# A change to a kernel

A Trainium2 kernel in raw Bass. Each change is traced through the code before it is run; then its result is given, and at the end why.

## The inputs

From the reference program:

~~~python
D_MODEL = 2048
BATCH = 1
SEQ = 256
DEPTH = 1
PLE_DIM = 256
ATTN_HEADS = 8
ATTN_HEAD_DIM = 128
ATTN_WIDTH = ATTN_HEADS * ATTN_HEAD_DIM
MOBA_BLOCK = 256
MOBA_TOPK = 3
MOBA_Q_BLOCK = 128
REL_BUCKETS = 32
REL_MAX_DISTANCE = 128
SSM_D_INNER = D_MODEL
SSM_HEAD_DIM = 64
SSM_HEADS = SSM_D_INNER // SSM_HEAD_DIM
SSM_GROUPS = 4
SSM_STATE = 128
SSM_CONV = 4
SSM_CHUNK = 256
SSM_CONV_DIM = SSM_D_INNER + 2 * SSM_GROUPS * SSM_STATE
SC_WIDTH = D_MODEL // 2
SC_CONV = 3
N_BRANCHES = 3
D_FF = 4 * D_MODEL
IN_PROJ_WIDTH = 3 * ATTN_WIDTH + SSM_D_INNER + SSM_CONV_DIM + SSM_HEADS + 3 * SC_WIDTH + N_BRANCHES * D_MODEL
NORM_EPS = 1e-6
NEG_INF = -1e30
kernel_name = "hybrid_moba_ssd_shortconv_trunk"
_drawn_inputs = setup_inputs
def setup_inputs(seed: int = 0) -> dict:
    key = jax.random.key(seed)
    ks = jax.random.split(key, 32)
    def w(k, fan_in, fan_out):
        return jax.random.normal(k, (DEPTH, fan_in, fan_out), jnp.float32) * fan_in ** -0.5
    def gain(k, width):
        return 1.0 + 0.05 * jax.random.normal(k, (DEPTH, width), jnp.float32)
    u = jax.random.uniform(ks[8], (DEPTH, SSM_HEADS), jnp.float32)
    dt0 = jnp.exp(u * (math.log(0.1) - math.log(0.001)) + math.log(0.001))
    return {
        "x": jax.random.normal(ks[0], (BATCH, SEQ, D_MODEL), jnp.float32),
        "p": jax.random.normal(ks[1], (DEPTH, BATCH, SEQ, PLE_DIM), jnp.float32),
        "rel_bias": 0.5 * jax.random.normal(ks[2], (REL_BUCKETS, ATTN_HEADS), jnp.float32),
        "g_mix_pre": gain(ks[3], D_MODEL),
        "w_in": w(ks[4], D_MODEL, IN_PROJ_WIDTH),
        "ssm_conv_w": jax.random.normal(ks[5], (DEPTH, SSM_CONV, SSM_CONV_DIM), jnp.float32) * SSM_CONV ** -0.5,
        "ssm_conv_b": 0.01 * jax.random.normal(ks[6], (DEPTH, SSM_CONV_DIM), jnp.float32),
        "ssm_dt_bias": dt0 + jnp.log(-jnp.expm1(-dt0)),
        "ssm_a_log": jnp.log(jax.random.uniform(ks[9], (DEPTH, SSM_HEADS), jnp.float32, 1.0, 16.0)),
        "ssm_d": 1.0 + 0.1 * jax.random.normal(ks[10], (DEPTH, SSM_HEADS), jnp.float32),
        "ssm_norm_g": gain(ks[11], SSM_D_INNER),
        "sc_conv_w": jax.random.normal(ks[12], (DEPTH, SC_CONV, SC_WIDTH), jnp.float32) * SC_CONV ** -0.5,
        "w_br_attn": w(ks[13], ATTN_WIDTH, D_MODEL),
        "w_br_ssm": w(ks[14], SSM_D_INNER, D_MODEL),
        "w_br_conv": w(ks[15], SC_WIDTH, D_MODEL),
        "w_out": w(ks[16], D_MODEL, D_MODEL),
        "g_mix_post": gain(ks[17], D_MODEL),
        "g_mlp_pre": gain(ks[18], D_MODEL),
        "w_mlp_up": w(ks[19], D_MODEL, D_FF),
        "w_mlp_down": w(ks[20], D_FF, D_MODEL),
        "g_mlp_post": gain(ks[21], D_MODEL),
        "g_ple_pre": gain(ks[22], D_MODEL),
        "w_ple_gate": w(ks[23], D_MODEL, D_MODEL),
        "w_ple_proj": w(ks[24], PLE_DIM, D_MODEL),
        "g_ple_post": gain(ks[25], D_MODEL),
    }
def setup_inputs(seed=0):
    import zlib
    import numpy as np
    out = dict(_drawn_inputs(seed))
    spreads = {}
    factors = {'ssm_conv_b': 8.0, 'g_ple_pre': 5.77}
    for name, (base, spread) in spreads.items():
        noise = np.random.default_rng([zlib.crc32(name.encode()), seed]).standard_normal(out[name].shape)
        drawn = base * np.exp(spread * noise) if base else spread * noise
        out[name] = __import__('jax').numpy.asarray(drawn.astype(out[name].dtype))
    for name, factor in factors.items():
        out[name] = (out[name] * factor).astype(out[name].dtype)
    return out
~~~

## The kernel

This version passes the check below. Parts that the changes do not touch are left out, as marked.

~~~python
from contextlib import ExitStack
import numpy as np
import concourse.bass as bass
from concourse import mybir
F32 = mybir.dt.float32
F32R = mybir.dt.float32r
ALU = mybir.AluOpType
ACT = mybir.ActivationFunctionType
AX = mybir.AxisListType
ds = bass.ds
P = 128
T = 256
D = 2048
DT = D // P
HEADS, BUCKETS = 8, 32
GROUPS, GROUP_HEADS, HEAD_DIM = 4, 8, 64
SSM_HEADS = GROUPS * GROUP_HEADS
EPS = 1e-6
MASKED = -1e30
CAUSAL = T + P
SLOTS = 4
# ... lines 22 to 47 left out
G_MIX_PRE, G_MLP_PRE, G_PLE_PRE, G_SSM, D_SKIP = (DT * i for i in range(5))
# ... lines 49 to 52 left out
def bucket_starts():
    n = np.arange(T)
    nf = np.maximum(n, 1).astype(np.float32)
    half = BUCKETS // 2
# ... lines 57 to 60 left out
def build(nc, wstream, x_in, x_tok_in, p_in, consts_in, heads_in, rel_in, gains_in, out):
# ... lines 62 to 64 left out
    def place(name, shape, dt=F32, where=None):
        size = 4 * int(np.prod(shape[1:]))
        if where is None:
            where = at[0]
            at[0] += (size + 31) // 32 * 32
        return nc.alloc_sbuf_tensor_at(name, shape, dt, offset=where)
# ... lines 71 to 75 left out
    whi = place("w_hi", [P, SLOTS, 1024], F32R)
    wlo = place("w_lo", [P, SLOTS, 1024], F32R)
# ... lines 78 to 80 left out
    act1 = place("act1", [P, DT, 2, T], F32R)
    w1 = region(16)
    merged = place("merged", [P, 2, D], where=w1)
    y = place("y", [P, 2, D], where=w1)
# ... lines 85 to 97 left out
    gain_mix = place("gain_mix", [P, D], where=w2)
# ... lines 99 to 123 left out
    emb = place("emb", [P, 2, D], where=w3 + 32768)
    gain_mlp = place("gain_mlp", [P, D], where=w3)
    gain_ple = place("gain_ple", [P, D], where=w3 + 8192)
    emb_gain = place("emb_gain", [P, 2, D], where=w3 + 16384)
# ... lines 128 to 131 left out
    rowbuf = place("rowbuf", [P, 2, 512], where=block_region)
# ... lines 133 to 135 left out
    squares = place("squares", [P, 2, 512], where=squares_region)
# ... lines 137 to 139 left out
    dt_raw = place("dt_raw", [SSM_HEADS, T])
    rs = place("rs", [P, T])
    ident = place("ident", [P, P])
    ones = place("ones", [P, P])
    consts = place("consts", [P, CONSTS])
# ... lines 145 to 151 stand in the diff
    scrap = place("scrap", [P, 4])
    rs_col = place("rs_col", [P, 2])
    assert at[0] <= nc.sbuf_usable_end, at[0]
    ctx = ExitStack()
    with ctx:
        def sem(name):
            return ctx.enter_context(nc.semaphore(name))
        ps = ctx.enter_context(nc.psum_tensor("ps", [P, 8, 512], F32))
        pair = [ps[:, 2 * g:2 * g + 2, :] for g in range(2)]
        bank = [ps[:, i, :] for i in range(8)]
        w_loaded = [sem(f"w_loaded{s}") for s in range(SLOTS)]
        hi_ready, lo_ready, unit_done = sem("hi_ready"), sem("lo_ready"), sem("unit_done")
# ... lines 164 to 202 left out
        group_squared, group_summed = sem("group_squared"), sem("group_summed")
        squares_added = sem("squares_added")
        group_var, group_std_ready, group_rs = sem("group_var"), sem("group_std_ready"), sem("group_rs")
        y_normed, y_ssm_hi, y_ssm_lo = sem("y_normed"), sem("y_ssm_hi"), sem("y_ssm_lo")
        p_hi, p_split = sem("p_hi"), sem("p_split")
# ... lines 208 to 216 stand in the diff
            return tensor[:, ds(2 * i, 2)]
        BRANCHES = 8
        NORM_AT = (10, 12, 14, 15)
        UP_COPIES = BLOCK0["gm"] - BRANCHES
        gate = ev.rearrange("p a b t -> p (a b t)").rearrange("p (k n) -> p k n", k=2)
        def m_bank(j, odd):
            return bank[4 + j % 2 * 2 + odd].rearrange("p (a t) -> p a t", a=2)
# ... lines 224 to 230 stand in the diff
                sp.dma_start(xT[:, 4 * i:4 * i + 4, :], x_in[:, 4 * i:4 * i + 4, :]).then_inc(x_loaded[i], 16)
            def load_w(n):
                sp.dma_start(raw[:, n, :], wstream[n]).then_inc(w_loaded[n], 16)
            sp.dma_start(consts[:, 0:DT], consts_in[:, 0:DT]).then_inc(gain_loaded, 16)
            sp.dma_start(xT[:, 0:2, :], x_in[:, 0:2, :]).then_inc(x_begun, 16)
# ... lines 236 to 242 left out
            for n in range(SLOTS, 2 * SLOTS):
                sp.wait_ge(lo_ready, n + 1 - SLOTS)
                sp.dma_start(raw[:, n % SLOTS, :], wstream[n]).then_inc(w_loaded[n % SLOTS], 16)
                if n == SLOTS:
                    load_x(3)
            with sp.Fori(2, UNITS // SLOTS) as it:
                for s in range(SLOTS):
                    sp.wait_ge(lo_ready, it * SLOTS + (s + 1 - SLOTS))
                    sp.dma_start(raw[:, s, :], wstream[ds(it * SLOTS + s, 1)]
                                 .rearrange("o p n -> (o p) n")).then_inc(w_loaded[s], 16)
            for n in range(UNITS // SLOTS * SLOTS, UNITS):
                sp.wait_ge(lo_ready, n + 1 - SLOTS)
                sp.dma_start(raw[:, n % SLOTS, :], wstream[n]).then_inc(w_loaded[n % SLOTS], 16)
            for i, (k, n0, n) in enumerate(OUT_PARTS):
                sp.wait_ge(out_ready, i + 1)
                sp.dma_start(out[:, k, n0:n0 + n], x_tok[:, k, n0:n0 + n]).then_inc(out_stored, 16)
            sp.wait_ge(out_stored, 16 * len(OUT_PARTS))
        @block.scalar
        def _(act):
            def split_hi(e, c):
                s = c % SLOTS
                act.wait_ge(w_loaded[s], e * 4 + 16 * (c // SLOTS + 1))
                if c >= SLOTS or not isinstance(e, int):
                    act.wait_ge(unit_done, e + (c + 1 - SLOTS))
                act.activation(whi[:, s, :], raw[:, s, :], ACT.Copy).then_inc(hi_ready, 1)
# ... lines 268 to 271 left out
            def copy_right(ue, uc, be, bc_):
                g = bc_ % 2
                act.wait_ge(unit_done, ue + (uc + 1))
                if bc_ >= 2 or not isinstance(be, int):
                    act.wait_ge(block_done, be + (bc_ - 1))
                act.activation(right[:, g], pair[g][:, :, T:2 * T], ACT.Copy).then_inc(right_copied, 1)
            def split_normed(j):
                for b in (2 * j, 2 * j + 1):
                    act.wait_ge(normed, b + 1)
                    act.activation(act1[:, 2 * b:2 * b + 2, 0, :], ev[:, b % 2], ACT.Copy)\
                       .then_inc(normed_hi, 1)
            def split_x(first, end):
                for kt in range(first, end):
                    act.activation(act0[:, kt, 0, :], xT[:, kt, :], ACT.Copy,
                                   scale=consts[:, G_MIX_PRE + kt:G_MIX_PRE + kt + 1]).then_inc(x_hi, 1)
            def square_x(j):
                for b in (2 * j, 2 * j + 1):
                    act.activation(x_sq[:, b, :], xT[:, 2 * b:2 * b + 2], ACT.Square).then_inc(x_squared, 1)
            def copy_v(b):
                act.wait_ge(unit_done, 8 * b + 8)
                if b == 0:
                    act.wait_ge(col_inverse, 1)
                for t in range(2):
                    i = act.activation(v_tok[:, t, 512 * b:512 * b + 512], pair[b][:, t, :], ACT.Copy,
                                       scale=rs_col[:, t:t + 1])
                i.then_inc(v_copied, 1)
            def sigmoid_gate(ue, uc, de, done):
                act.wait_ge(unit_done, ue + (uc + 1))
                act.wait_ge(block_done, de + done)
                act.activation(gate, pair[1], ACT.Sigmoid).then_inc(gate_ready, 1)
# ... lines 302 to 308 left out
            act.activation(whi[:, 0, 0:512], raw[:, 0, 0:512], ACT.Copy).then_inc(first_hi, 1)
            act.activation(whi[:, 0, 512:1024], raw[:, 0, 512:1024], ACT.Copy).then_inc(hi_ready, 1)
# ... lines 311 to 316 left out
            for c in range(16):
# ... lines 318 to 323 left out
                if c == 9:
                    act.wait_ge(col_var, 1)
                    act.activation(rs_col[:, :], rs_col[:, :], ACT.Sqrt).then_inc(col_std, 1)
                    act.wait_ge(var_ready, 1)
                    act.activation(rs[:, :], rs[:, :], ACT.Sqrt).then_inc(std_ready, 1)
# ... lines 329 to 346 left out
            with act.Fori(0, 8) as h:
                for c in range(8):
                    step(h * 8, U + c)
                    if c == 1:
                        act.wait_ge(negmax_ready, h + 1)
                        act.activation(att[:, 0:P], att[:, 0:P], ACT.Exp, bias=negmax[:, 0:1],
                                       accum_out=denom[:, 0:1])
                        act.activation(att[:, P:CAUSAL], att[:, P:CAUSAL], ACT.Exp, bias=negmax[:, 1:2],
                                       accum_out=denom[:, 1:2]).then_inc(exp_ready, 1)
# ... lines 356 to 364 left out
            act.wait_ge(unit_done, U + 2)
# ... lines 366 to 395 left out
            def group_std(g):
                act.wait_ge(group_var, g + 1)
                act.activation(rg[:, :], rg[:, :], ACT.Sqrt).then_inc(group_std_ready, 1)
            def segments(g, half, two):
                if two == 0:
                    act.wait_ge(a_rows_loaded[half], g * 16 + 16)
                for i in (2 * two, 2 * two + 1):
# ... lines 403 to 405 left out
                    act.activation(decay[half][:, i, T:CAUSAL], a_rows[:, h, P:T], ACT.Relu,
                                   bias=a_tok[:, 1, ds(g * 8 + h, 1)], scale=-1.0).then_inc(seg_ready[half], 1)
            def decay_exp(g, half):
                act.wait_ge(seg_ready[half], g * 4 + 4)
                act.activation(decay[half][:, :, :], decay[half][:, :, :], ACT.Exp, scale=-1.0)\
                   .then_inc(decay_ready[half], 1)
# ... lines 412 to 414 left out
            def group(g, first=False, last=False):
                for c in range(16):
# ... lines 417 to 441 left out
                    if c == 15:
                        act.wait_ge(y_gated, g + 1)
                        act.activation(group_sq[:, :, :], z[:, :, :], ACT.Square).then_inc(group_squared, 1)
# ... lines 445 to 468 left out
            def post_squares(k, b, src):
# ... lines 470 to 473 left out
                for t in range(2):
                    act.activation(squares[:, t, :], src[:, t, :], ACT.Square,
                                   accum_out=post_parts[:, t, b:b + 1]).then_inc(post_squared, 1)
            def pre_squares(k, j):
# ... lines 478 to 482 left out
                for t in range(2):
                    i = act.activation(squares[:, t, :], x_tok[:, t, 512 * j:512 * j + 512], ACT.Square,
                                       accum_out=pre_parts[:, t, j:j + 1])
                i.then_inc(pre_squared, 1)
            def turned_split(k, j, gain):
                for kt in range(4 * j, 4 * j + 4):
# ... lines 489 to 492 left out
                    act.activation(act1[:, kt, 0, :], turned_tile(kt), ACT.Copy,
                                   scale=consts[:, gain + kt:gain + kt + 1]).then_inc(turned_hi, 1)
            def emb_copy(i):
                act.wait_ge(unit_done, UNIT0[f"emb{i}"] + 1)
                src = ps[:, 6:8, :] if i % 2 else pair[BLOCK0[NEXT[i // 2]] % 2]
                act.activation(emb[:, :, 512 * i:512 * i + 512], src, ACT.Copy).then_inc(emb_copied, 1)
            def turn(k, gain):
                act.wait_ge(post_var, k + 1)
                act.activation(post_rs[:, :], post_rs[:, :], ACT.Sqrt).then_inc(post_std, 1)
                emb_copy(2 * k)
                step(0, UNIT0[f"emb{2 * k}"])
                turned_split(k, 0, gain)
                emb_copy(2 * k + 1)
                step(0, UNIT0[f"emb{2 * k + 1}"])
            U, B = UNIT0["out"], BLOCK0["out"]
            for b in range(4):
# ... lines 509 to 512 left out
                act.wait_ge(unit_done, U + 8 * b + 8)
                post_squares(0, b, pair[(B + b) % 2])
# ... lines 515 to 547 left out
            def gated(b):
                act.wait_ge(unit_done, U + 8 * b + 8)
                if b:
                    act.wait_ge(ple_gained, b)
                for t in range(2):
                    act.activation(gate[:, t, :], pair[(B + b) % 2][:, t, :], ACT.Sigmoid,
                                   scale=pre_rs[:, t:t + 1]).then_inc(ple_gate, 1)
            def squared(b):
                if b:
                    act.wait_ge(ple_squared, 2 * b)
                else:
# ... lines 559 to 566 stand in the diff
                    turned_split(1, c // 2 + 1, G_PLE_PRE)
                if c in (3, 4, 5, 6):
                    pre_squares(1, c - 3)
                if c == 8:
                    act.wait_ge(pre_var, 2)
                    act.activation(pre_rs[:, :], pre_rs[:, :], ACT.Sqrt).then_inc(pre_std, 1)
                if c == 9:
                    act.wait_ge(pre_inverse, 2)
                    gated(0)
                if c == 10:
                    squared(0)
                if c in (16, 24):
# ... lines 579 to 599 stand in the diff
                s = c % SLOTS
                dve.wait_ge(hi_ready, e + (c + 1))
                dve.tensor_tensor(wlo[:, s, :], raw[:, s, :], whi[:, s, :], ALU.subtract)\
                   .then_inc(lo_ready, 1)
            def step(e, c):
# ... lines 605 to 607 left out
            def sum_to(dst, be, bc_, signal, uncopied=0):
                g = bc_ % 2
                dve.wait_ge(right_copied, be + (bc_ + 1 - uncopied))
                dve.tensor_tensor(dst, pair[g][:, :, 0:T], right[:, g], ALU.add).then_inc(signal, 1)
            def column(i):
                return consts[:, ds(i, 1)]
            def norm_x(j):
# ... lines 615 to 623 left out
                for b in (2 * j, 2 * j + 1):
                    dve.wait_ge(normed_hi, b + 1)
                    dve.tensor_tensor(act1[:, 2 * b:2 * b + 2, 1, :], ev[:, b % 2],
                                      act1[:, 2 * b:2 * b + 2, 0, :], ALU.subtract).then_inc(normed_lo, 1)
# ... lines 628 to 633 left out
            def add_squares(first, end):
                for b in range(first, end):
# ... lines 636 to 638 left out
                    dve.tensor_tensor(x_sq[:, 0, :], x_sq[:, 0, :], x_sq[:, b, :], ALU.add).then_inc(x_sq_added, 1)
# ... lines 640 to 643 left out
            dve.tensor_tensor(wlo[:, 0, 0:512], raw[:, 0, 0:512], whi[:, 0, 0:512], ALU.subtract)\
               .then_inc(first_lo, 1)
            dve.wait_ge(hi_ready, 1)
            dve.tensor_tensor(wlo[:, 0, 512:1024], raw[:, 0, 512:1024], whi[:, 0, 512:1024], ALU.subtract)\
# ... lines 648 to 654 left out
            for c in range(16):
# ... lines 656 to 665 left out
                if c == 9:
# ... lines 667 to 672 left out
                    dve.reciprocal(rs_col[:, :], rs_col[:, :]).then_inc(col_inverse, 1)
                if c == 10:
                    dve.wait_ge(std_ready, 1)
                    dve.reciprocal(rs[:, :], rs[:, :]).then_inc(rs_ready, 1)
# ... lines 677 to 693 left out
            with dve.Fori(0, 8) as h:
                for c in range(8):
                    step(h * 8, U + c)
                    if c == 0:
                        dve.wait_ge(scores_done, h + 1)
                        scale = float(P) ** -0.5
# ... lines 700 to 708 left out
                    if c == 2:
                        dve.wait_ge(exp_ready, h + 1)
                        dve.reciprocal(denom[:, :], denom[:, :]).then_inc(denom_inv, 1)
# ... lines 712 to 729 left out
            dve.scalar_tensor_tensor(dt_raw[:, :], bank[2 * (B % 2)][0:SSM_HEADS, 0:T], head_consts[:, 0:1],
                                     right[0:SSM_HEADS, B % 2, 0, :], ALU.add, ALU.add).then_inc(block_done, 1)
            def gate_branch(ue, uc, ge, gates, n, first):
                dve.wait_ge(unit_done, ue + (uc + 1))
                dve.wait_ge(gate_ready, ge + gates)
                if first:
                    dve.tensor_tensor(merged[:, :, n], pair[0], gate, ALU.mult).then_inc(block_done, 1)
                    return
                dve.tensor_tensor(rowbuf[:, :, :], pair[0], gate, ALU.mult).then_inc(branch_gated, 1)
# ... lines 739 to 801 left out
            for c in range(8):
# ... lines 803 to 806 left out
                if c == 1:
                    dve.wait_ge(soft_act, 2)
                    dve.tensor_scalar(s_one[:, :], s_exp[:, :], 1.0, None, ALU.add).then_inc(soft_dve, 1)
                    dve.wait_ge(soft_dve, 2)
                    dve.tensor_scalar(s_dif[:, :], s_one[:, :], -1.0, None, ALU.add).then_inc(soft_dve, 1)
# ... lines 812 to 960 left out
            def post_sums(k):
                dve.wait_ge(post_squared, 8 * k + 8)
                dve.tensor_reduce(post_rs[:, :], post_parts[:, :, :], AX.X, ALU.add).then_inc(post_added, 1)
# ... lines 964 to 966 left out
            def post_root(k):
                dve.wait_ge(post_std, k + 1)
                dve.reciprocal(post_rs[:, :], post_rs[:, :]).then_inc(post_inverse, 1)
# ... lines 970 to 1002 left out
            def pre_chain(k):
                dve.wait_ge(pre_squared, 4 * k + 4)
                dve.tensor_reduce(pre_rs[:, :], pre_parts[:, :, :], AX.X, ALU.add).then_inc(pre_added, 1)
                dve.wait_ge(pre_added, k + 1)
                dve.tensor_scalar(pre_rs[:, :], pre_rs[:, :], 1.0 / D, EPS, ALU.mult, ALU.add).then_inc(pre_var, 1)
# ... lines 1008 to 1024 left out
            def hidden(be, qe, b):
                g = (BLOCK0["mlp"] + b) % 2
                dve.wait_ge(right_copied, qe + (UP_COPIES + b + 1))
                dve.tensor_tensor(ev[:, b % 2], pair[g][:, :, 0:T], right[:, g], ALU.add).then_inc(up_summed, 1)
# ... lines 1029 to 1034 left out
            def down_sums(e, b, first):
                n = slice(512 * b, 512 * b + 512)
                src = pair[(BLOCK0["mlp"] + b) % 2]
                dve.wait_ge(unit_done, e + (UNIT0["mlp"] + 32 + 8 * b + 8))
                for t in range(2):
                    if first:
                        i = dve.tensor_scalar(y[:, t, n], src[:, t, :], pre_rs[:, t:t + 1], None, ALU.mult)
                    else:
                        i = dve.scalar_tensor_tensor(y[:, t, n], src[:, t, :], pre_rs[:, t:t + 1], y[:, t, n],
                                                     ALU.mult, ALU.add)
                i.then_inc(block_done, 1)
            def post_gain(b, dst):
                n = slice(512 * b, 512 * b + 512)
# ... lines 1048 to 1050 left out
            def quarter(e, be, qe, first=False, last_=False):
# ... lines 1052 to 1058 left out
                for b in range(2 * first, 8):
                    for c in range(4):
                        step(e, U + 4 * b + c)
                        if first and b == 4:
                            if c == 0:
                                pre_chain(0)
                            if c == 1:
                                dve.wait_ge(pre_var, 1)
                                dve.reciprocal(pre_rs[:, :], pre_rs[:, :]).then_inc(pre_inverse, 1)
# ... lines 1068 to 1077 left out
                if last_:
                    post_gain(3, rowbuf[:, :, :])
# ... lines 1080 to 1087 left out
            def gated(b):
                n = slice(512 * b, 512 * b + 512)
                for t in range(2):
                    dve.wait_ge(ple_gate, 2 * b + t + 1)
                    if b:
                        dve.wait_ge(ple_squared, 2 * b)
                    dve.tensor_tensor(rowbuf[:, t, :], gate[:, t, :], emb[:, t, n], ALU.mult).then_inc(ple_gated, 1)
                dve.wait_ge(emb_scaled, b + 1)
                dve.tensor_tensor(emb_gain[:, :, n], gate, emb_gain[:, :, n], ALU.mult).then_inc(ple_gained, 1)
            dve.wait_ge(emb_copied, 4)
            for c in range(32):
# ... lines 1099 to 1101 left out
                    pre_chain(1)
                if c == 8:
                    dve.wait_ge(pre_std, 1)
                    dve.reciprocal(pre_rs[:, :], pre_rs[:, :]).then_inc(pre_inverse, 1)
                if c == 9:
                    gated(0)
                if c in (15, 23):
                    gated(c // 8)
# ... lines 1110 to 1127 stand in the diff
                    if k == t:
                        at_ = slice(n0, n0 + w)
                        dve.scalar_tensor_tensor(x_tok[:, k, at_], emb_gain[:, k, at_], ple_rs[:, k:k + 1],
                                                 x_tok[:, k, at_], ALU.mult, ALU.add).then_inc(out_ready, 1)
        @block.gpsimd
        def _(pool):
            pool.memset(ones[:, :], 1.0).then_inc(made, 1)
            pool.memset(ident[:, :], 0.0).then_inc(ident_made, 1)
            pool.wait_ge(ident_made, 1)
            pool.affine_select(out=ident[:, :], in_=ident[:, :], compare_op=ALU.not_equal, fill=1.0, base=0,
# ... lines 1138 to 1147 left out
            pool.wait_ge(unit_done, 8)
            pool.dma_start(pT[:, :, :], p_in).then_inc(p_loaded, 16)
            pool.dma_start(bias_rows.ap()[:, 0, :], bias_row[:, :]).then_inc(bias_stored, 16)
            for i in range(7):
                n = 1 << i
                pool.wait_ge(bias_stored, 16 * (i + 1))
                pool.wait_ge(unit_done, 8 + 3 * (i + 1))
                pool.dma_start(bias_rows.ap()[:, n:2 * n, :], bias_rows.ap()[:, 0:n, :]).then_inc(bias_stored, 16)
            pool.wait_ge(bias_stored, 16 * 8)
            for h in range(HEADS):
                pool.wait_ge(unit_done, 32 + h)
# ... lines 1159 to 1170 left out
            for i in range(4):
                pool.wait_ge(normed, 8)
                pool.wait_ge(unit_done, UNIT0["ga"] + 8 * i)
                n = slice(1024 * (i % 2), 1024 * (i % 2) + 1024)
# ... lines 1175 to 1186 left out
            def load_rows(first, half):
                pool.dma_start(a_rows[:, 4 * half:4 * half + 4, :],
                               rows[ds(first + 4 * half, 4), :].partition_broadcast(P))\
                    .then_inc(a_rows_loaded[half], 16)
            load_rows(0, 0)
            load_rows(0, 1)
            with pool.Fori(0, GROUPS - 1) as g:
                for half in range(2):
                    pool.wait_ge(seg_ready[half], g * 4 + 4)
                    load_rows(g * 8 + 8, half)
            pool.wait_ge(unit_done, UNIT0["out"])
            pool.dma_start(gain_mix[:, :], gains_in[0].partition_broadcast(P)).then_inc(mix_gain_loaded, 16)
            for i, (tile, after) in enumerate(((gain_mlp, 16), (gain_ple, 24))):
                pool.wait_ge(unit_done, UNIT0["mlp"] + after)
                pool.dma_start(tile[:, :], gains_in[i + 1].partition_broadcast(P)).then_inc(gains_loaded, 16)
            pool.wait_ge(gains_loaded, 32)
            for b in range(4):
                n = slice(512 * b, 512 * b + 512)
                pool.wait_ge(unit_done, UNIT0["mlp"] + 40 if b < 2 else UNIT0["ple"] + 10)
                pool.wait_ge(emb_copied, b + 1)
# ... lines 1207 to 1212 stand in the diff
                s, g = c % SLOTS, bc_ % 2
                place = place or (lambda i, t: i * 256 + t * P)
                if first and (bc_ >= 2 or not isinstance(be, int)):
                    pe.wait_ge(block_done, be + (bc_ - 1))
                for i, kt in enumerate(kts):
# ... lines 1218 to 1220 left out
                    for t in range(tiles):
                        at_ = place(i, t)
                        pe.matmul(bank[2 * g + t], whi[:, s, at_:at_ + P], a.rearrange("p a t -> p (a t)"),
                                  start=first and i == 0, stop=False)
                    for t in range(tiles):
                        at_ = place(i, t)
                        mm = pe.matmul(bank[2 * g + t][:, T:2 * T], wlo[:, s, at_:at_ + P], a[:, 0, :],
                                       start=False, stop=last and i == len(kts) - 1)
                return mm
            def rows_unit(e, c, acts, kt, into, first, last, split=None, raw_x=False, tiles=(0, 1)):
                s = c % SLOTS
                pe.wait_ge(lo_ready, e + (c + 1))
                for i in range(2):
                    if split is not None:
                        pe.wait_ge(turned_lo, split + kt + i + 1)
                    if raw_x:
                        pe.wait_ge(x_lo, kt + i + 1)
                    for t in tiles:
                        out_ = into[:, t, :]
                        hi = acts[:, kt + i, 0, t * P:t * P + P]
                        lo = acts[:, kt + i, 1, t * P:t * P + P]
                        n = slice(512 * i, 512 * i + 512)
                        pe.matmul(out_, hi, whi[:, s, n], start=first and i == 0, stop=False)
                        pe.matmul(out_, hi, wlo[:, s, n], start=False, stop=False)
                        mm = pe.matmul(out_, lo, whi[:, s, n], start=False, stop=last and i == 1)
                if 1 in tiles:
                    mm.then_inc(unit_done, 1)
                elif last:
                    mm.then_inc(tile_done, 1)
            def rows_block(e, c, acts, be, bc_):
                pe.wait_ge(block_done, be + (bc_ - 1))
                for j in range(8):
                    rows_unit(e, c + j, acts, 2 * j, pair[bc_ % 2], j == 0, j == 7)
            def unit(e, c, act_of, j, be, bc_, n=BLOCK, split=None):
                pe.wait_ge(lo_ready, e + (c + 1))
                products(e, c, act_of, range(4 * j, 4 * j + 4), be, bc_, j == 0, j == n - 1, split=split)\
                    .then_inc(unit_done, 1)
# ... lines 1258 to 1260 left out
            for i in range(16):
                pe.matmul(bank[6][:, 0:P], ones[:, :], ones[:, :], start=True, stop=True)
            def highs(c, kt, n):
                pe.wait_ge(x_hi, kt + 1)
                for t in range(2):
                    pe.matmul(pair[0][:, t, :], act0[:, kt, 0, t * P:t * P + P], whi[:, c % SLOTS, n],
                              start=kt == 0, stop=False)
                pe.wait_ge(x_lo, kt + 1)
                for t in range(2):
                    pe.matmul(pair[0][:, t, :], act0[:, kt, 1, t * P:t * P + P], whi[:, c % SLOTS, n],
                              start=False, stop=False)
            def lows(c, kt, n):
                for t in range(2):
                    mm = pe.matmul(pair[0][:, t, :], act0[:, kt, 0, t * P:t * P + P], wlo[:, c % SLOTS, n],
# ... lines 1275 to 1284 left out
            lows(0, 1, halves[1]).then_inc(unit_done, 1)
            for c in range(1, 6):
# ... lines 1287 to 1290 left out
                for i in range(2):
                    mm = lows(c, 2 * c + i, halves[i])
                mm.then_inc(unit_done, 1)
# ... lines 1294 to 1314 left out
            with pe.Fori(0, 8) as h:
                for c in range(8):
# ... lines 1317 to 1323 left out
                    if c == 3:
                        pe.wait_ge(probs_ready, h + 1)
                        for k in range(3):
                            mm = pe.transpose(bank[6][:, k * P:k * P + P], att[:, k * P:k * P + P], ident[:, :])
                        mm.then_inc(probsT_done, 1)
# ... lines 1329 to 1335 left out
            for j in range(2):
                pe.wait_ge(lo_ready, U + j + 1)
                products(0, U + j, of(act1), range(8 * j, 8 * j + 8), 0, B, j == 0, j == 1, tiles=1,
                         place=lambda i, t: i * P).then_inc(unit_done, 1)
# ... lines 1340 to 1357 left out
            for c in range(8):
# ... lines 1359 to 1365 left out
                if c == 5:
                    pe.wait_ge(a_ready, 1)
                    pe.wait_ge(cb_masked, GROUPS)
                    for i, src in enumerate((dtv, a_cum)):
                        for k in range(2):
                            mm = pe.transpose(bank[4][:, 64 * i + 32 * k:64 * i + 32 * k + 32],
                                              src[:, k * P:k * P + P], ident[0:SSM_HEADS, 0:SSM_HEADS])
                    mm.then_inc(tok_done, 1)
# ... lines 1374 to 1379 left out
            def group(g, first=False, last=False):
                for c in range(16):
# ... lines 1382 to 1389 left out
                    if c == 8:
                        pe.wait_ge(xs_ready, g + 1)
                        for k in range(2):
                            for t in range(4):
                                mm = pe.transpose(bank[4 + k][:, t * P:t * P + P], xs[:, t, k * P:k * P + P],
                                                  ident[:, :])
                        mm.then_inc(xsT_done, 1)
                    for half in range(2 if c == 12 else 0):
                        pe.wait_ge(xdt_ready, g + 1)
                        pe.wait_ge(mix_ready[half], g + 1)
                        for i0 in (0, 2):
# ... lines 1401 to 1406 left out
                            for h, y, i in heads:
                                mm = pe.matmul(y[:, P:T], xdt[:, 1, h * HEAD_DIM:(h + 1) * HEAD_DIM],
                                               decay[half][:, i, T:CAUSAL], start=False, stop=True)
                        mm.then_inc(y_done, 1)
# ... lines 1411 to 1414 left out
            def turn_merged(j):
# ... lines 1416 to 1418 left out
                for odd in range(2):
                    for a in range(2):
                        for t in range(2):
                            kt = 4 * j + 2 * a + odd
                            mm = pe.transpose(m_bank(j, odd)[:, a, t * P:t * P + P],
                                              merged[:, t, kt * P:kt * P + P], ident[:, :])
                    mm.then_inc(m_turned, 1)
# ... lines 1426 to 1442 left out
            for b in range(4):
# ... lines 1444 to 1446 left out
                for j in range(8):
                    if b == 0 and j % 2 == 0:
                        pe.wait_ge(m_lo, j + 2)
                    rows_unit(0, U + 8 * b + j, act3, 2 * j, pair[(B + b) % 2], j == 0, j == 7)
                    if b == 0 and j == 2:
                        turn_merged(3)
            def turn_chunk(k, j):
# ... lines 1454 to 1458 left out
                for odd in range(2):
                    for kt in (4 * j + odd, 4 * j + odd + 2):
                        for t in range(2):
                            mm = pe.transpose(turned_tile(kt)[:, t * P:t * P + P],
                                              x_tok[:, t, kt * P:kt * P + P], ident[:, :])
                    mm.then_inc(turned, 1)
            def turn(k):
# ... lines 1466 to 1470 left out
                rows_unit(0, UNIT0[f"emb{2 * k}"], p_act, 0, pair[B % 2], True, True)
                rows_unit(0, UNIT0[f"emb{2 * k + 1}"], p_act, 0, ps[:, 6:8, :], True, True)
# ... lines 1473 to 1481 left out
            def ups(e, c, be, bc_, n):
                for i in range(n):
                    for j in range(4):
                        unit(e, c + 4 * i + j, of(act1), j, be, bc_ + i)
# ... lines 1486 to 1488 left out
            for c in range(8):
                unit(0, U + c, of(act1), c // 2, 0, B + c % 2, split=0)
# ... lines 1491 to 1500 left out
            for c in range(28):
                if c in (0, 8):
                    pe.wait_ge(block_done, B + c // 8 - 1)
                if c in (16, 24):
                    pe.wait_ge(ple_gate, 2 * (c // 8) - 2)
                rows_unit(0, U + c, act1, 2 * (c % 8), pair[(B + c // 8) % 2], c % 8 == 0, c % 8 == 7,
                          split=16 if c < 8 else None)
                turn_on(1, c)
            for t in range(2):
                for c in range(28, 32):
                    rows_unit(0, U + c, act1, 2 * (c % 8), pair[(B + 3) % 2], False, c == 31, tiles=(t,))
def _blocks(w, c0, c1):
    k = w.shape[0]
    a = w[:, c0:c1].reshape(k // 512, 4, P, (c1 - c0) // 256, 256)
    return a.transpose(3, 0, 2, 1, 4).reshape((c1 - c0) // 256, k // 512, P, 1024)
def _rows(w):
    k, n = w.shape
    return w.reshape(k // 256, 2, P, n // 512, 512).transpose(3, 0, 2, 1, 4).reshape(-1, P, 1024)
def _in_turns(blocks):
# ... lines 1520 to 1523 left out
def kernel(**inputs):
# ... lines 1525 to 1537 left out
    put(_blocks(w, XBC + D, DTC))
    dt = np.concatenate([w[:, DTC:SB], np.zeros((D, P - SSM_HEADS), w.dtype)], axis=1)
    put(dt.reshape(2, 8, P, P).transpose(0, 2, 1, 3))
    for g0, branch in ((G, a["w_br_attn"][0]), (G + 2 * D, a["w_br_conv"][0])):
        gates, branches = _rows(w[:, g0:g0 + D]), _rows(branch)
# ... lines 1543 to 1545 left out
    xsb, zb = _blocks(w, XBC, XBC + D), _blocks(w, Z, XBC)
    gates, branches = _rows(w[:, G + D:G + 2 * D]), _rows(a["w_br_ssm"][0])
# ... lines 1548 to 1555 left out
    emb = _rows(a["w_ple_proj"][0])
    put(_rows(a["w_out"][0]))
    put(emb[:2])
    up, down = a["w_mlp_up"][0], a["w_mlp_down"][0]
    for q in range(4):
        ups = _blocks(up, D * q, D * (q + 1))
        put(ups if q else _in_turns(ups))
        put(_rows(down[D * q:D * (q + 1)]))
    put(emb[2:])
# ... lines 1565 to 1594 left out
~~~

## The check

Each version is built for the chip and then run in the instruction-level simulator with its race detector on. The run must end, and the outputs must be finite and agree with the reference within bounds. A version can fail by a data race, a semaphore race, a deadlock, NaN or inf, wrong values, a read of memory that it has not written, or a refusal by the build. The simulator fills memory that was never written with NaN and refuses most reads of bytes that still belong to an earlier tile. The race detector takes semaphore waits and drains, with what follows from them, as order. Queue order serves between TensorE's matmuls and transposes, except in the row-tile case below; on another engine it does not order a compute instruction's write after an earlier compute instruction's read, whatever the distance. It also counts as data races, when nothing orders them, two engines on one PSUM bank and 32-partition quadrant, reads included; two matmuls from different row tiles of one tiling mode into one bank and quadrant; and two Pool instructions in which different Q7 cores both read or both write the same 16 partitions, the cores being counted from each operand's start partition. A wait on an engine's compute instruction covers its earlier compute instructions. Most reads of SBUF or PSUM bytes last written under another tensor's name are refused, padding included.

## Change 1, to the kernel above

~~~diff
--- before.py
+++ after.py
@@ -145,7 +145,7 @@
     head_consts = place("head_consts", [SSM_HEADS, 2])
     post_parts = place("post_parts", [P, 2, 4])
     pre_parts = place("pre_parts", [P, 2, 4])
-    ple_parts = place("ple_parts", [P, 2, 4])
+    ple_parts = place("ple_parts", [P, 2, 6])
     post_rs = place("post_rs", [P, 2])
     pre_rs = place("pre_rs", [P, 2])
     ple_rs = place("ple_rs", [P, 2])
@@ -208,9 +208,8 @@
         up_summed, hidden_hi = sem("up_summed"), sem("hidden_hi")
         ple_gate, emb_scaled, ple_gated, ple_squared, ple_gained = (
             sem("ple_gate"), sem("emb_scaled"), sem("ple_gated"), sem("ple_squared"), sem("ple_gained"))
-        tile_done = sem("tile_done")
-        ple_added, ple_var, ple_std, ple_inverse = (
-            sem("ple_added"), sem("ple_var"), sem("ple_std"), sem("ple_inverse"))
+        tile_done, power_made = sem("tile_done"), sem("power_made")
+        ple_added, ple_inverse = sem("ple_added"), sem("ple_inverse")
         out_ready, out_stored = sem("out_ready"), sem("out_stored")
         block = ctx.enter_context(nc.Block())
         def two(tensor, i):
@@ -224,7 +223,8 @@
         NEXT = ("mlp", "ple")
         def turned_tile(kt):
             return bank[4 + kt // 4 % 2 * 2 + kt % 2][:, kt // 2 % 2 * T:kt // 2 % 2 * T + T]
-        OUT_PARTS = ((0, 0, 1024), (0, 1024, 1024), (1, 0, 1024), (1, 1024, 512), (1, 1536, 512))
+        OUT_PARTS = ((0, 0, 1024), (0, 1024, 1024), (1, 0, 512), (1, 512, 512), (1, 1024, 512), (1, 1536, 512))
+        LAST_PARTS = ((0, 0, 512, 3), (1, 0, 256, 3), (1, 256, 256, 4))
         @block.sync
         def _(sp):
             def load_x(i):
@@ -559,8 +559,8 @@
                     act.wait_ge(pre_squared, 8)
                 for t in range(2):
                     act.wait_ge(ple_gated, 2 * b + t + 1)
-                    act.activation(squares[:, t, :], rowbuf[:, t, :], ACT.Square, accum_out=ple_parts[:, t, b:b + 1])\
-                       .then_inc(ple_squared, 1)
+                    act.activation(squares[:, t, :], rowbuf[:, t, :], ACT.Square, scale=float(D) ** -0.5,
+                                   accum_out=ple_parts[:, t, b:b + 1]).then_inc(ple_squared, 1)
             for c in range(32):
                 step(0, U + c)
                 if c in (0, 2, 4):
@@ -579,21 +579,24 @@
                     squared(c // 8 - 1)
                 if c in (15, 23):
                     gated(c // 8)
+            def last_gate(t, n0, w):
+                n = slice(n0, n0 + w)
+                act.activation(gate[:, t, n], pair[(B + 3) % 2][:, t, n], ACT.Sigmoid,
+                               scale=pre_rs[:, t:t + 1]).then_inc(ple_gate, 1)
+            def last_squares(i, t, n0, w, part):
+                n = slice(n0, n0 + w)
+                act.wait_ge(ple_gated, 7 + i)
+                act.activation(squares[:, t, n], rowbuf[:, t, n], ACT.Square, scale=float(D) ** -0.5,
+                               accum_out=ple_parts[:, t, part:part + 1]).then_inc(ple_squared, 1)
             act.wait_ge(ple_gained, 3)
-            for t in range(2):
-                if t == 0:
-                    act.wait_ge(tile_done, 1)
-                else:
-                    act.activation(scrap[:, 1:2], ones[:, 0:1], ACT.Sigmoid)
-                    act.wait_ge(unit_done, U + 32)
-                act.activation(gate[:, t, :], pair[(B + 3) % 2][:, t, :], ACT.Sigmoid,
-                               scale=pre_rs[:, t:t + 1]).then_inc(ple_gate, 1)
-                act.activation(scrap[:, 2 + t:3 + t], ones[:, 0:1], ACT.Sqrt)
-                act.wait_ge(ple_gated, 7 + t)
-                act.activation(squares[:, t, :], rowbuf[:, t, :], ACT.Square, accum_out=ple_parts[:, t, 3:4])\
-                   .then_inc(ple_squared, 1)
-                act.wait_ge(ple_var, t + 1)
-                act.activation(ple_rs[:, t:t + 1], ple_rs[:, t:t + 1], ACT.Sqrt).then_inc(ple_std, 1)
+            act.wait_ge(tile_done, 1)
+            last_gate(*LAST_PARTS[0][:3])
+            last_squares(0, *LAST_PARTS[0])
+            act.wait_ge(unit_done, U + 32)
+            for part in LAST_PARTS[1:]:
+                last_gate(*part[:3])
+            for i in (1, 2):
+                last_squares(i, *LAST_PARTS[i])
         @block.vector
         def _(dve):
             def split_lo(e, c):
@@ -1110,18 +1113,18 @@
             n = slice(1536, 2048)
             dve.wait_ge(ple_squared, 6)
             dve.wait_ge(emb_scaled, 4)
+            dve.wait_ge(power_made, 3)
             for t in range(2):
-                dve.wait_ge(ple_gate, 7 + t)
-                dve.tensor_tensor(rowbuf[:, t, :], gate[:, t, :], emb[:, t, n], ALU.mult).then_inc(ple_gated, 1)
+                for i, (k, n0, w, part) in enumerate(LAST_PARTS):
+                    if k == t:
+                        here, there = slice(n0, n0 + w), slice(1536 + n0, 1536 + n0 + w)
+                        dve.wait_ge(ple_gate, 7 + i)
+                        dve.tensor_tensor(rowbuf[:, t, here], gate[:, t, here], emb[:, t, there], ALU.mult)\
+                           .then_inc(ple_gated, 1)
                 dve.tensor_tensor(emb_gain[:, t, n], gate[:, t, :], emb_gain[:, t, n], ALU.mult)\
                    .then_inc(ple_gained, 1)
-                dve.wait_ge(ple_squared, 7 + t)
+                dve.wait_ge(ple_squared, 7 + 2 * t)
                 dve.tensor_reduce(ple_rs[:, t:t + 1], ple_parts[:, t, :], AX.X, ALU.add).then_inc(ple_added, 1)
-                dve.wait_ge(ple_added, t + 1)
-                dve.tensor_scalar(ple_rs[:, t:t + 1], ple_rs[:, t:t + 1], 1.0 / D, EPS, ALU.mult, ALU.add)\
-                   .then_inc(ple_var, 1)
-                dve.wait_ge(ple_std, t + 1)
-                dve.reciprocal(ple_rs[:, t:t + 1], ple_rs[:, t:t + 1]).then_inc(ple_inverse, 1)
                 dve.wait_ge(ple_inverse, t + 1)
                 dve.wait_ge(ple_gained, 4 + t)
                 for k, n0, w in OUT_PARTS:
@@ -1207,6 +1210,14 @@
                 for k in range(2):
                     i = pool.tensor_tensor(emb_gain[:, k, n], emb[:, k, n], gain_ple[:, n], ALU.mult)
                 i.then_inc(emb_scaled, 1)
+            pool.memset(scrap[:, 3:4], -0.5).then_inc(power_made, 1)
+            pool.memset(ple_parts[:, :, 5:6], EPS).then_inc(power_made, 1)
+            pool.memset(ple_parts[:, 0, 4:5], 0.0).then_inc(power_made, 1)
+            pool.wait_ge(power_made, 1)
+            for t in range(2):
+                pool.wait_ge(ple_added, t + 1)
+                pool.tensor_tensor(ple_rs[:, t:t + 1], ple_rs[:, t:t + 1], scrap[:, 3:4], ALU.pow)\
+                    .then_inc(ple_inverse, 1)
         @block.tensor
         def _(pe):
             def products(e, c, act_of, kts, be, bc_, first, last, tiles=2, place=None, split=None):
~~~

### Trace

1. The diff, in order.
 - `ple_parts` goes from [P,2,4] to [P,2,6].
 - Semaphores: `ple_var` and `ple_std` go, `power_made` comes.
 - `OUT_PARTS` goes from 5 to 6 entries, and `LAST_PARTS` (3 entries) is new.
 - `squared(b)` gains `scale=float(D) ** -0.5`.
 - The ACT tail becomes `last_gate`/`last_squares`. Three kinds of `scrap` write and the `Sqrt` on `ple_rs` go.
 - The DVE tail runs over `LAST_PARTS`, loses the `tensor_scalar` and `reciprocal`, and gains `wait_ge(power_made, 3)`.
 - Pool gains three memsets and two `pow` instructions on `ple_rs`.

2. Space. `place` rounds up to 32 bytes. The old `ple_parts` takes 2·4·4 = 32 bytes, the new one 2·6·4 = 48, rounded to 64. Growth is 32 bytes per partition; the total cannot be formed because regions are left out. The tile has its own address and overlays nothing printed.

3. Is every column of `ple_parts` written before `tensor_reduce(..., ple_parts[:, t, :])` reads six of them?
 - t=0: columns 0 to 2 come from `squared(0..2)`, column 3 from `LAST_PARTS[0] = (0, 0, 512, 3)`, column 4 from `memset(ple_parts[:, 0, 4:5], 0.0)`, column 5 from the EPS memset.
 - t=1: columns 0 to 2 as before, column 3 from (1,0,256,3), column 4 from (1,256,256,4), column 5 from the EPS memset over both t.
 Twelve of twelve are written, each once, so no memset overwrites a partial sum.

4. Are those writes ordered with the reduce? `dve.wait_ge(power_made, 3)` comes before the t loop, and all three Pool memsets increment it. `ple_squared` counts 2 per `squared` call, so 6, then 7, 8 and 9 from `last_squares`. The wait is `7 + 2 * t`: 7 at t=0 (part 0 done), 9 at t=1 (parts 1 and 2 done). Both counts match.

5. `ple_gate` and `ple_gated`. Three `gated` calls give `ple_gate` 6; the parts give 7, 8, 9. DVE waits `7 + i` for i = 0 at t=0, then 1 and 2 at t=1. DVE's `gated` gives `ple_gated` 6, then 7, 8, 9; ACT waits `ple_gated, 7 + i`. The PE waits at c=16 and c=24 ask for 2 and 4, unaffected.

6. PSUM. For t=0, `last_gate` reads bank (B+3)%2·2 after `tile_done` 1, which PE raises at c=31 with `tiles=(0,)`. PE then writes the other bank of the pair for t=1. A different bank is no collision by the Trainium skill's PSUM page. Parts 1 and 2 read that second bank after `unit_done` U+32: 28 units plus the four with 1 in tiles make 32. The two reads of it are on one engine.

7. Reused SBUF, write after read.
 - `gate`: its last readers are DVE's products in `gated(2)`, covered by `act.wait_ge(ple_gained, 3)`. Parts 1 and 2 write gate[:,1,0:256] and [:,1,256:512], disjoint from what DVE reads for t=0.
 - `rowbuf`: ACT's reads in `squared(2)` are covered by DVE's `ple_squared, 6`.
 - `squares`: ACT overwrites its own earlier output. `last_squares(0)` waits `ple_gated` 7, which DVE raises only after seeing `ple_squared` 6, so the earlier squares are complete. Parts 1 and 2 write separate halves of t=1.
 The removed Sigmoid and Sqrt warm-ups carried no semaphore.

8. DVE's `emb_gain[:, t, n]` product reads the full gate[:, t, :]. At t=0 the single 512-wide part covers it; at t=1 both 256-wide parts have been waited for. `emb_scaled` 4 covers Pool's write.

9. Pool's power. `scrap[:, 3:4]` was formerly written by ACT's `scrap[:, 2 + t:3 + t]` at t=1; that line is gone. Lines that may use other scrap columns are left out. The memset of -0.5 is first to raise `power_made`, and `pool.wait_ge(power_made, 1)` precedes the `pow`. Could the second memset meet that wait instead? All increments come from one Pool queue, which the skill gives as strict FIFO per core, and a wait on a later Pool instruction covers the earlier. All operands start at partition 0, so each core keeps its own 16 partitions.

10. `ple_rs`. DVE's reduce raises `ple_added` to t+1; Pool waits t+1, reads and writes column t in place, and raises `ple_inverse`; DVE waits t+1 before using it as a scalar. At t=1 DVE writes column 1 while Pool's work on column 0 is already complete. The chain is closed both ways.

11. Is `pow` as a `tensor_tensor` on Pool allowed? The operands are three fp32 SBUF columns of 128 partitions, no PSUM. The Trainium skill does not say which engines take `pow`. The printed lines show nothing against it; this remains the open risk.

12. Values. Square of x·D^-0.5, summed, is the mean square; adding the 0 and EPS columns gives mean + EPS, and the power -0.5 gives the reciprocal root. Columns 0 to 2 also get the scale, since `squared` changed in the same diff. EPS is added once per t, undivided, matching the old `1.0 / D, EPS` form.

13. Cycles. DVE needs `power_made` 3, which Pool raises after its emb loop; that loop waits for `unit_done` UNIT0["ple"]+10 and `emb_copied`, neither of which depends on DVE's tail. At t=0: ACT gates, DVE multiplies, ACT squares, DVE reduces, Pool powers, DVE writes out. ACT's later wait on U+32 depends only on PE, whose last blocks need earlier events. No loop arises.

14. Output. `OUT_PARTS` gives two DVE stores' worth at t=0 and four at t=1, in tuple order, so `out_ready` i+1 names part i. Row 1 is covered as 0–512, 512–1024, 1024–1536, 1536–2048. The final wait uses `len(OUT_PARTS)`, now 96.

15. Weighing: every count and buffer traced closes. The riskiest new access is the in-place `pow` on `ple_rs` across DVE and Pool, closed by `pool.wait_ge(ple_added, t + 1)` and `dve.wait_ge(ple_inverse, t + 1)`. Residual doubt lies in the legality of `pow` on Pool and in unseen uses of `scrap`. A pass is forecast.

Verdict before the run: it passes the check (chance of passing: 84 in 100).

### Result

The version passed the check. It also gave the right result on a Trainium2 chip.

## Why change 1 passed

A near version failed with a data race:

~~~text
PsumBankConflict: PSUM bank conflict (core 0): Activation READ(ps) and the earlier PE WRITE(ps) both use PSUM bank 1, partitions 0-31, and nothing orders them: the earlier instruction is PE instruction #9391 and engine Activation is only synchronized with PE instructions through #9387.
Prior Instruction I-11281 :  PE Matmult out=[dt.float32@ps_set+768:[[4096, 128], [1, 256]]] in=[dt.float32r@w_hi_50_set+2816:[[4096, 128], [1, 256]], dt.float32r@act1_54_set+4736:[[8192, 128], [1, 128]]] start_tensor_calc=False stop_tensor_calc=False tile_size=(128, 128) tile_position=(0, 0) 
[cut]
~~~

From that version to this one (the hunks that bear on the fault; 3 others are left out):

~~~diff
--- before.py
+++ after.py
@@ -209,6 +209,6 @@
         ple_gate, emb_scaled, ple_gated, ple_squared, ple_gained = (
             sem("ple_gate"), sem("emb_scaled"), sem("ple_gated"), sem("ple_squared"), sem("ple_gained"))
-        tile_done, half_done, power_made = sem("tile_done"), sem("half_done"), sem("power_made")
-        ple_added, ple_var, ple_inverse = sem("ple_added"), sem("ple_var"), sem("ple_inverse")
+        tile_done, power_made = sem("tile_done"), sem("power_made")
+        ple_added, ple_inverse = sem("ple_added"), sem("ple_inverse")
         out_ready, out_stored = sem("out_ready"), sem("out_stored")
         block = ctx.enter_context(nc.Block())
@@ -580,18 +580,22 @@
                 if c in (15, 23):
                     gated(c // 8)
-            act.wait_ge(ple_gained, 3)
-            for i, (t, n0, w, part) in enumerate(LAST_PARTS):
+            def last_gate(t, n0, w):
                 n = slice(n0, n0 + w)
-                if i == 0:
-                    act.wait_ge(tile_done, 1)
-                elif i == 1:
-                    act.wait_ge(half_done, 1)
-                else:
-                    act.wait_ge(unit_done, U + 32)
                 act.activation(gate[:, t, n], pair[(B + 3) % 2][:, t, n], ACT.Sigmoid,
                                scale=pre_rs[:, t:t + 1]).then_inc(ple_gate, 1)
+            def last_squares(i, t, n0, w, part):
+                n = slice(n0, n0 + w)
                 act.wait_ge(ple_gated, 7 + i)
                 act.activation(squares[:, t, n], rowbuf[:, t, n], ACT.Square, scale=float(D) ** -0.5,
                                accum_out=ple_parts[:, t, part:part + 1]).then_inc(ple_squared, 1)
+            act.wait_ge(ple_gained, 3)
+            act.wait_ge(tile_done, 1)
+            last_gate(*LAST_PARTS[0][:3])
+            last_squares(0, *LAST_PARTS[0])
+            act.wait_ge(unit_done, U + 32)
+            for part in LAST_PARTS[1:]:
+                last_gate(*part[:3])
+            for i in (1, 2):
+                last_squares(i, *LAST_PARTS[i])
         @block.vector
         def _(dve):
@@ -1511,18 +1518,7 @@
                           split=16 if c < 8 else None)
                 turn_on(1, c)
-            for c in range(28, 32):
-                rows_unit(0, U + c, act1, 2 * (c % 8), pair[(B + 3) % 2], False, c == 31, tiles=(0,))
-            for half in range(2):
+            for t in range(2):
                 for c in range(28, 32):
-                    s, kt = (U + c) % SLOTS, 2 * (c % 8)
-                    for i in range(2):
-                        out_ = pair[(B + 3) % 2][:, 1, 256 * half:256 * half + 256]
-                        n = slice(512 * i + 256 * half, 512 * i + 256 * half + 256)
-                        hi, lo = act1[:, kt + i, 0, P:T], act1[:, kt + i, 1, P:T]
-                        pe.matmul(out_, hi, whi[:, s, n], start=False, stop=False)
-                        pe.matmul(out_, hi, wlo[:, s, n], start=False, stop=False)
-                        mm = pe.matmul(out_, lo, whi[:, s, n], start=False,
-                                       stop=half == 1 and c == 31 and i == 1)
-                mm.then_inc(half_done if half == 0 else unit_done, 1 if half == 0 else 4)
+                    rows_unit(0, U + c, act1, 2 * (c % 8), pair[(B + 3) % 2], False, c == 31, tiles=(t,))
 def _blocks(w, c0, c1):
     k = w.shape[0]
~~~

The likeliest place to break is the new split of ACT's read of row tile t=1. `LAST_PARTS` has two 256-column parts in one PSUM bank: (1, 0, 256, 3) and (1, 256, 256, 4).

In the near version PE also worked by halves. ACT read the first half after `act.wait_ge(half_done, 1)` while PE wrote the second half. The message's write at `ps_set+768` is 512 + 256: bank 1, columns 256 to 511. Its operands fit the second half's first unit: `w_hi` offset 2816 is slot 2, column 768, and `act1` offset 4736 is k-tile 9, the high part, tokens from P (c=28, i=1). ACT was ordered only through PE #9387, likely the last matmul of half 0; #9391 is four later. The reading line is not named; likely it is the Sigmoid of part 1.

The deciding rule is by bank and quadrant, not by address. It stands in the check's text, the message and the Trainium skill's PSUM page.

In the passing version PE finishes both halves together in `rows_unit(..., tiles=(t,))`, and `act.wait_ge(unit_done, U + 32)` stands before both calls in `for part in LAST_PARTS[1:]`. The earlier `last_gate(*LAST_PARTS[0][:3])`, after `tile_done`, reads bank 0 while PE fills bank 1.

The trace in hindsight. Step 6 decided it: t=0 reads the other bank, and both t=1 reads follow U+32. Step 15 ranked the in-place `pow` as riskiest, while the near version's failure lay in the PSUM bank. Step 1 is false in "Three kinds of `scrap` write": two writing lines are removed, one to `scrap[:, 1:2]` and one to `scrap[:, 2 + t:3 + t]`. The counts recomputed in steps 2 to 5 and 14 hold: 32 bytes of growth, twelve columns, `ple_squared` 9, 96 for the stores. Step 11's doubt, `pow` on Pool, is settled: the build took it and the chip gave the right result. Step 9 left other uses of `scrap` to unprinted lines; the pass shows no conflict there.

To carry over. When a consumer's read of a PSUM tile is split into column parts, check that its wait covers the producer's last write to the whole bank and quadrant, not only to the columns read, unless the producer waits for that read before it writes there again.
